# A change to a kernel

A Trainium2 kernel in Tile. Each change is traced through the code before it is run; then its result is given, and at the end why.

## The inputs

From the reference program:

~~~python
D_MODEL = 2048
BATCH = 1
SEQ = 256
DEPTH = 2
GRID_W = 64
HEAD_DIM = 128
NA_HEADS = 4
NA_WIN_ROWS = 8
NA_WIN_COLS = 16
MLA_HEADS = 6
MLA_Q_RANK = 512
MLA_KV_RANK = 256
MLA_NOPE = 128
MLA_ROPE = 64
MLA_V = 128
MLA_Q_BLOCK = 128
ROPE_THETA = 10000.0
SWA_HEADS = 6
SWA_KV_HEADS = 2
SWA_WINDOW = 128
SWA_BLOCK = 128
D_A = NA_HEADS * HEAD_DIM
D_B = MLA_HEADS * MLA_V
D_C = SWA_HEADS * HEAD_DIM
D_MIX = D_A + D_B + D_C
IN_A = 3 * D_A
IN_B = MLA_Q_RANK + MLA_KV_RANK + MLA_ROPE
IN_C = (SWA_HEADS + 2 * SWA_KV_HEADS) * HEAD_DIM
D_IN = IN_A + IN_B + IN_C
D_FF = -(-8 * D_MODEL // (3 * 256)) * 256
DEEPNORM_ALPHA = (2 * DEPTH) ** 0.25
DEEPNORM_BETA = (8 * DEPTH) ** -0.25
LN_EPS = 1e-5
RMS_EPS = 1e-6
NEG_INF = -1e30
kernel_name = "hybrid_parallel_heads_encoder"
_drawn_inputs = setup_inputs
def setup_inputs(seed: int = 0) -> dict:
    key = jax.random.key(seed)
    ks = jax.random.split(key, 20)
    L, D = DEPTH, D_MODEL
    nrm = jax.random.normal
    beta = DEEPNORM_BETA
    col_scale = np.ones((D_IN,), dtype=np.float32)
    col_scale[2 * D_A:3 * D_A] = beta
    v_c0 = IN_A + IN_B + (SWA_HEADS + SWA_KV_HEADS) * HEAD_DIM
    col_scale[v_c0:v_c0 + SWA_KV_HEADS * HEAD_DIM] = beta
    ukv_scale = np.ones((MLA_HEADS, MLA_NOPE + MLA_V), dtype=np.float32)
    ukv_scale[:, MLA_NOPE:] = beta
    ukv_scale = ukv_scale.reshape(-1)
    return {
        "x": nrm(ks[0], (BATCH, SEQ, D), jnp.float32),
        "c": nrm(ks[1], (BATCH, D), jnp.float32),
        "w_ada": nrm(ks[2], (L, D, 6 * D), jnp.float32) * (0.1 * D ** -0.5),
        "b_ada": nrm(ks[3], (L, 6 * D), jnp.float32) * 0.01,
        "w_in": nrm(ks[4], (L, D, D_IN), jnp.float32) * (D ** -0.5) * jnp.asarray(col_scale),
        "na_rpb": nrm(ks[5], (L, NA_HEADS, 2 * NA_WIN_ROWS - 1, 2 * NA_WIN_COLS - 1), jnp.float32) * 0.1,
        "mla_q_norm": 1.0 + 0.02 * nrm(ks[6], (L, MLA_Q_RANK), jnp.float32),
        "mla_kv_norm": 1.0 + 0.02 * nrm(ks[7], (L, MLA_KV_RANK), jnp.float32),
        "mla_w_uq": nrm(ks[8], (L, MLA_Q_RANK, MLA_HEADS * (MLA_NOPE + MLA_ROPE)), jnp.float32) * (MLA_Q_RANK ** -0.5),
        "mla_w_ukv": nrm(ks[9], (L, MLA_KV_RANK, MLA_HEADS * (MLA_NOPE + MLA_V)), jnp.float32) * (MLA_KV_RANK ** -0.5) * jnp.asarray(ukv_scale),
        "swa_sink": nrm(ks[10], (L, SWA_HEADS), jnp.float32) * 0.5,
        "out_norm_g": 1.0 + 0.02 * nrm(ks[11], (L, D_MIX), jnp.float32),
        "w_o": nrm(ks[12], (L, D_MIX, D), jnp.float32) * (D_MIX ** -0.5) * beta,
        "ln1_g": 1.0 + 0.02 * nrm(ks[13], (L, D), jnp.float32),
        "ln1_b": 0.02 * nrm(ks[14], (L, D), jnp.float32),
        "w_gu": nrm(ks[15], (L, D, 2 * D_FF), jnp.float32) * (D ** -0.5),
        "w_down": nrm(ks[16], (L, D_FF, D), jnp.float32) * (D_FF ** -0.5) * beta,
        "ln2_g": 1.0 + 0.02 * nrm(ks[17], (L, D), jnp.float32),
        "ln2_b": 0.02 * nrm(ks[18], (L, D), jnp.float32),
    }
def setup_inputs(seed=0):
    import zlib
    import numpy as np
    out = dict(_drawn_inputs(seed))
    spreads = {}
    factors = {'na_rpb': 3.061,
     'mla_q_norm': 8.0,
     'mla_kv_norm': 6.67,
     'swa_sink': 8.0,
     'out_norm_g': 5.299}
    for name, (base, spread) in spreads.items():
        noise = np.random.default_rng([zlib.crc32(name.encode()), seed]).standard_normal(out[name].shape)
        drawn = base * np.exp(spread * noise) if base else spread * noise
        out[name] = __import__('jax').numpy.asarray(drawn.astype(out[name].dtype))
    for name, factor in factors.items():
        out[name] = (out[name] * factor).astype(out[name].dtype)
    return out
~~~

## The kernel

This version passes the check below. Parts that the changes do not touch are left out, as marked.

~~~python
import math
from contextlib import ExitStack
import numpy as np
import concourse.bass as bass
import concourse.tile as tile
from concourse import mybir
from concourse._compat import with_exitstack
F32 = mybir.dt.float32
F32R = mybir.dt.float32r
AF = mybir.ActivationFunctionType
ALU = mybir.AluOpType
AX = mybir.AxisListType
PSUM = bass.MemoryType.PSUM
P = 128
D = 2048
S = 256
L = 2
KT = D // P
GRID_W = 64
WIN_COLS = 16
A_HEADS = 4
B_HEADS = 6
C_HEADS = 6
C_KV = 2
ROPE = 64
D_FF = 5632
NFF = D_FF // P
FFG = 4
GSZ = NFF // FFG
ALPHA = (2 * L) ** 0.25
LN_EPS = 1e-5
RMS_EPS = 1e-6
BIG = 1e30
SC_AC = 128 ** -0.5
# ... lines 35 to 48 stand in the diff
    wp = ctx.enter_context(tc.tile_pool(name="wp", bufs=1))
    sb = ctx.enter_context(tc.tile_pool(name="sb", bufs=1))
    ps = ctx.enter_context(tc.tile_pool(name="ps", bufs=1, space=PSUM))
    def t2k(name):
        return sb.tile([P, 512], F32, tag="t2k", bufs=T2K, name=name)
    def t2kr(name):
        return sb.tile([P, 512], F32R, tag="t2k", bufs=T2K, name=name)
    def t1k(name):
        return sb.tile([P, S], F32, tag="t1k", bufs=T1K, name=name)
    def tmp(name, tag="tmp", bufs=6):
        return sb.tile([P, S], F32, tag=tag, bufs=bufs, name=name)
    def small(name, n=2):
        return sb.tile([P, n], F32, tag="small", bufs=24, name=name)
    def pg(name):
        return ps.tile([P, 512], F32, tag="g", bufs=4, name=name)
    def pa(tag, bufs, name):
        return ps.tile([P, 512], F32, tag=tag, bufs=bufs, name=name)
    cs = cst.tile([P, NCONST], F32, name="cs")
    ident = cs[:, C_ID:C_ID + P]
    fold = cs[:, C_FOLD:C_FOLD + P]
# ... lines 69 to 74 stand in the diff
    sy.dma_start(out=vec, in_=vecs)
    sy.dma_start(out=cs, in_=consts)
    snk = cst.tile([P, L * C_HEADS], F32, name="snk")
    sy.dma_start(out=snk, in_=sink)
# ... lines 79 to 84 stand in the diff
    ve.memset(eps_ln, LN_EPS)
    eps_rms = cst.tile([P, 1], F32, name="eps_rms")
    ve.memset(eps_rms, RMS_EPS)
    ax = cst.tile([P, KT, S], F32, name="ax")
    def vcol(l, c, n=1):
        return vec[:, l * NVEC + c:l * NVEC + c + n]
    mods = {}
    for l in range(L):
        for part in range(6):
            mods[l, part] = cst.tile([P, KT], F32, name=f"mod{l}_{part}")
# ... lines 95 to 124 stand in the diff
        return i.ins if hasattr(i, "ins") else i
    def after(*ins):
        st = ExitStack()
        for i in ins:
# ... lines 129 to 141 stand in the diff
        c0 = 0
        for i, n in enumerate(splits):
# ... lines 144 to 150 stand in the diff
            res.append((c0, n, hi, lo))
            c0 += n
        def get(c, n):
            for s0, m, hi, lo in res:
                if s0 <= c and c + n <= s0 + m:
                    return hi[:, c - s0:c - s0 + n], lo[:, c - s0:c - s0 + n]
            raise AssertionError
        return get
    def gemm_t(acc, get, c0, X, kts):
        for i, k in enumerate(kts):
            h, lo = get(c0 + i * P, P)
            pe.matmul(acc[:], lhsT=h, rhs=X[k][:], start=(i == 0), stop=False)
            last_mm[0] = raw_ins(pe.matmul(acc[:, :S], lhsT=lo, rhs=X[k][:, :S], start=False,
                                           stop=(i == len(kts) - 1)))
    def gemm_block(accs, src, X, gates=None, lo_eng=None):
# ... lines 166 to 172 stand in the diff
                for i, acc in enumerate(accs):
                    h, lo = get((j * nb + i) * P, P)
                    pe.matmul(acc[:], lhsT=h, rhs=xk[:], start=(k == 0), stop=False)
                    pe.matmul(acc[:, :S], lhsT=lo, rhs=xk[:, :S], start=False, stop=(k == KT - 1))
    def combine(acc, dst, scale=1.0):
        t = tmp(f"cmb{uid[0]}")
        if isinstance(scale, float):
            ac.activation(out=t, in_=acc[:, S:], func=AF.Copy, scale=scale)
        else:
            ac.activation(out=t, in_=acc[:, S:], func=AF.Identity, scale=scale)
        ve.scalar_tensor_tensor(out=dst, in0=acc[:, :S], scalar=scale, in1=t, op0=ALU.mult, op1=ALU.add)
    def split(u, dst):
        ac.activation(out=dst[:, :S], in_=u, func=AF.Copy)
        return ve.tensor_tensor(out=dst[:, S:], in0=u, in1=dst[:, :S].bitcast(F32), op=ALU.subtract)
    def token_stat(sums, n, cols, st):
        for j, s_ in enumerate(sums):
            for h in range(2):
                c = cols[j] + h
                last_mm[0] = raw_ins(pe.matmul(st[:, c:c + 1], lhsT=s_[:, h * P:(h + 1) * P], rhs=n, start=True,
                                               stop=True))
    inv = {}
    for nm in (512, 256, 768, 2048):
        inv[nm] = cst.tile([P, 1], F32, name=f"inv{nm}")
        ve.memset(inv[nm], 1.0 / nm)
    def rms_bcast(sumsq, n, name):
        st = pa("y", 1, f"st_{name}")
        token_stat([sumsq], inv[n], [0], st)
        r = small(f"r_{name}")
        ac.activation(out=r, in_=st[:, 0:2], func=AF.Sqrt, bias=eps_rms[:, 0:1], scale=1.0)
        ve.reciprocal(out=r, in_=r)
        dg = tmp(f"dg_{name}", "dg", 2)
        for h in range(2):
            ve.tensor_scalar(out=dg[:, h * P:(h + 1) * P], in0=ident, scalar1=r[:, h:h + 1], scalar2=None,
                             op0=ALU.mult)
        bc = pa("y", 1, f"bc_{name}")
        pe.matmul(bc[:, :S], lhsT=ones, rhs=dg[:], start=True, stop=True)
        return bc
    def acc_sq(acc_tile, src, first, name):
        if first:
            ac.activation(out=acc_tile, in_=src, func=AF.Square)
        else:
            t = tmp(name)
# ... lines 215 to 220 stand in the diff
        rs = small(f"rs_{name}")
        pp = sb.tile([P, 2, S], F32, tag="pp", bufs=2, name=f"pp_{name}")
        dg = tmp(f"dg_{name}", "dg", 2)
        for t in range(2):
            st = sc[:, t * S:(t + 1) * S]
            if bias is None:
                ve.tensor_reduce(out=mn[:, t:t + 1], in_=st, axis=AX.X, op=ALU.min)
                src = st
            else:
                ve.tensor_tensor_reduce(out=pp[:, t], in0=st, in1=bias(t), op0=ALU.add, op1=ALU.min,
                                        scale=1.0, scalar=3.0e38, accum_out=mn[:, t:t + 1])
                src = pp[:, t]
            if nsink is not None:
                ve.tensor_tensor(out=mn[:, t:t + 1], in0=mn[:, t:t + 1], in1=nsink, op=ALU.min)
            ac.activation(out=pp[:, t], in_=src, func=AF.Exp, scale=-1.0, bias=mn[:, t:t + 1],
                          accum_out=rs[:, t:t + 1])
        if nsink is not None:
            es = small(f"es_{name}")
# ... lines 239 to 247 stand in the diff
                pe.matmul(ptp[:, b * S + t * P:b * S + (t + 1) * P], lhsT=pp[:, t, b * P:(b + 1) * P],
                          rhs=dg[:, t * P:(t + 1) * P], start=True, stop=True)
        pt = sb.tile([P, 512], F32, tag="pts", bufs=2, name=f"pt_{name}")
        ac.activation(out=pt, in_=ptp, func=AF.Copy)
        for b in range(2):
            pe.matmul(yacc, lhsT=V[b][:, vcol0:vcol0 + P], rhs=pt[:, b * S:(b + 1) * S],
                      start=(b == 0), stop=(b == 1))
    def qk_score(q, k):
        def f(sc):
            for t in range(2):
                pe.matmul(sc[:, t * S:(t + 1) * S], lhsT=q[:, t * P:(t + 1) * P], rhs=k[:], start=True, stop=True)
        return f
    def first_x(k):
        ada(2)
        if k % 4 == 0:
            sy.dma_start(out=ax[:, k:k + 4], in_=xT[:, k:k + 4])
        u = tmp(f"u0_{k}")
        ac.activation(out=u, in_=ax[:, k], func=AF.Identity, scale=mods[0, 1][:, k:k + 1],
                      bias=mods[0, 0][:, k:k + 1])
        xk = t2kr(f"X0_{k}")
        split(u, xk)
        po.tensor_scalar(out=ax[:, k], in0=ax[:, k], scalar1=ALPHA, scalar2=None, op0=ALU.mult)
        return xk
    def rms_scale_split(raws, bc, gcol, name):
        res = []
        for i, r in enumerate(raws):
            ve.scalar_tensor_tensor(out=r, in0=r, scalar=gcol(i), in1=bc[:, :S], op0=ALU.mult, op1=ALU.mult)
            y = t2kr(f"{name}_{i}")
            split(r, y)
            res.append(y)
        return res
    def spin(name, n):
        d_ = pa("s", 2, f"spin{name}")
        with after(last_mm[0]):
            for _ in range(n):
                pe.matmul(d_[:], lhsT=xspin[:, :P], rhs=xspin[:], start=True, stop=True)
    def ln_and_next(l, which, s1, s2, last, q1, a1):
        gb = V_LN1G if which == 1 else V_LN2G
        spin(f"a{l}_{which}", 6)
        st = pa("y", 1, f"lnst{l}_{which}")
        token_stat([s1, s2], inv[2048], [0, 2], st)
        spin(f"b{l}_{which}", 6)
        m = sb.tile([P, 8], F32, tag="lnsm", bufs=2, name=f"lnm{l}_{which}")
        ac.activation(out=m[:, 4:6], in_=st[:, 0:2], func=AF.Square)
        ve.tensor_tensor(out=m[:, 4:6], in0=st[:, 2:4], in1=m[:, 4:6], op=ALU.subtract)
        ac.activation(out=m[:, 6:8], in_=m[:, 4:6], func=AF.Sqrt, bias=eps_ln[:, 0:1], scale=1.0)
        ve.reciprocal(out=m[:, 0:2], in_=m[:, 6:8])
# ... lines 295 to 301 stand in the diff
                last_d = raw_ins(ve.tensor_scalar(out=d_, in0=ident, scalar1=m[:, i:i + 1], scalar2=None,
                                                  op0=ALU.mult))
# ... lines 304 to 318 stand in the diff
            return None, None, None
# ... lines 320 to 353 stand in the diff
            if n == 0:
                ac.activation(out=s1, in_=ax[:, n], func=AF.Copy)
                ac.activation(out=s2, in_=ax[:, n], func=AF.Square)
            else:
                q = tmp(f"rq_{name}")
                i1 = ac.activation(out=q, in_=ax[:, n], func=AF.Square)
                (ve if n == KT - 1 else po).tensor_tensor(out=s1, in0=s1, in1=ax[:, n], op=ALU.add)
                d1 = ve.tensor_tensor(out=s2, in0=s2, in1=q, op=ALU.add)
                return raw_ins(d1), raw_ins(i1)
        return None
    allk = list(range(KT))
    made, X, gates = first_x, {}, None
    for l in range(L):
        def w_in_tile(n, dst, scale=1.0):
            get = wload(w_in[l, n], 2048, (1024, 1024))
            acc = pg(f"in{l}_{n}")
            gemm_t(acc, get, 0, X, allk)
            combine(acc, dst, scale)
        def v_proj(src, width, npieces, name):
            acc = [pg(f"v{name}{l}_{h}") for h in range(2)]
            per = KT // npieces
            for p_ in range(npieces):
                get = wload(src[l, p_], 2048, (1024, 1024))
                for j in range(per):
                    k = p_ * per + j
                    hi, lo = get(j * width, width)
                    for h in range(2):
                        xh = X[k][:, h * P:(h + 1) * P]
# ... lines 382 to 385 left out
                        pe.matmul(o, lhsT=xl, rhs=hi, start=False, stop=(k == KT - 1))
                V = []
            for h in range(2):
                v = t2k(f"V{name}{l}_{h}")
                ac.activation(out=v[:, :width], in_=acc[h][:, :width], func=AF.Copy)
                V.append(v)
            return V
        qa = [t1k(f"qa{l}_{h}") for h in range(A_HEADS)]
        ka = [t1k(f"ka{l}_{h}") for h in range(A_HEADS)]
        nba = sb.tile([P, A_HEADS, 384], F32, tag="nba", bufs=1, name=f"nba{l}")
        sy.dma_start(out=nba, in_=rpb[l])
        if l == 0:
            accs = [pg(f"in{l}_{i}") for i in range(4)] + [pa("s", 2, f"in{l}_{i}") for i in (4, 5)]
            accs += [pa("pt", 1, f"in{l}_6"), pa("y", 1, f"in{l}_7")]
        else:
            accs = [pa("s", 2, f"in{l}_{i}") for i in (0, 1)] + [pg(f"in{l}_{i}") for i in (2, 3)]
        def x_of(k):
            X[k] = made(k)
            return X[k]
        gemm_block(accs, w_in[l], x_of, gates, None if l == 0 else (ve, po))
        credit[1] = RATE[l][0]
        for i, acc in enumerate(accs):
            combine(acc, qa[i] if i < A_HEADS else ka[i - A_HEADS], -SC_AC if i < A_HEADS else 1.0)
        for i in range(len(accs), 2 * A_HEADS):
            w_in_tile(i, ka[i - A_HEADS])
        for h in range(A_HEADS):
            nv = nba[:, h].rearrange("p (r c) -> p r c", c=GRID_W)
            ve.scalar_tensor_tensor(out=nv, in0=nv, scalar=-1.0,
                                    in1=maskc.unsqueeze(1).to_broadcast([P, 6, GRID_W]),
                                    op0=ALU.mult, op1=ALU.add)
        Va = v_proj(w_va, 512, 4, "a")
        Y = [None] * KT
        def group(name, heads, run_head, gofs, kofs):
            ys = []
            sq = t1k(f"sq{name}{l}")
            for h in range(heads):
# ... lines 422 to 428 stand in the diff
            for i, y in enumerate(rms_scale_split(ys, bc, lambda i: vcol(l, V_GN + kofs + i), f"Y{name}{l}")):
                Y[kofs + i] = y
        def head_a(h, yacc):
            attend(f"a{l}_{h}", qk_score(qa[h], ka[h]),
                   lambda t: nba[:, h, (2 - 2 * t) * GRID_W:(6 - 2 * t) * GRID_W], None, None, Va, h * P, yacc)
        group("a", A_HEADS, head_a, 0, 0)
        cq = [t1k(f"cq{l}_{i}") for i in range(4)]
        ckv = [t1k(f"ckv{l}_{i}") for i in range(2)]
        kr = t1k(f"kr{l}")
        sqk = t1k(f"sqk{l}")
        sqq = t1k(f"sqq{l}")
        w_in_tile(22, kr)
        ve.tensor_tensor(out=kr, in0=kr, in1=cossin, op=ALU.mult)
        kpp = pa("pt", 1, f"kpp{l}")
        pe.matmul(kpp[:, :S], lhsT=fold, rhs=kr[:], start=True, stop=True)
        kpe = t1k(f"kpe{l}")
        ac.activation(out=kpe, in_=kpp[:, :S], func=AF.Copy)
        for i in range(2):
            w_in_tile(20 + i, ckv[i])
            acc_sq(sqk, ckv[i], i == 0, f"sqkt{l}_{i}")
        for i in range(4):
            w_in_tile(16 + i, cq[i])
            acc_sq(sqq, cq[i], i == 0, f"sqqt{l}_{i}")
        bc = rms_bcast(sqk, 256, f"kv{l}")
        Xkv = rms_scale_split(ckv, bc, lambda i: vcol(l, V_KVN + i), f"Xkv{l}")
        get = wload(w_ukv[l, :, 0:1536], 1536, (768, 768))
        kn = []
        for h in range(B_HEADS):
            acc = pg(f"kn{l}_{h}")
            gemm_t(acc, get, h * 256, Xkv, [0, 1])
            k_ = t1k(f"kn{l}_{h}")
            combine(acc, k_)
            kn.append(k_)
        get = wload(w_ukv[l, :, 1536:3072], 1536, (768, 768))
        vb = sb.tile([P, 2, 768], F32, tag="nba", bufs=1, name=f"vb{l}")
        Vb = [vb[:, h] for h in range(2)]
        for h in range(2):
            for j in range(2):
                acc = pg(f"vb{l}_{h}_{j}")
                o = acc[:, :384]
                for k in range(2):
                    hi, lo = get(k * 768 + j * 384, 384)
                    xh = Xkv[k][:, h * P:(h + 1) * P]
                    xl = Xkv[k][:, S + h * P:S + (h + 1) * P]
                    pe.matmul(o, lhsT=xh, rhs=hi, start=(k == 0), stop=False)
                    pe.matmul(o, lhsT=xh, rhs=lo, start=False, stop=False)
                    pe.matmul(o, lhsT=xl, rhs=hi, start=False, stop=(k == 1))
                ac.activation(out=Vb[h][:, j * 384:(j + 1) * 384], in_=o, func=AF.Copy)
        bc = rms_bcast(sqq, 512, f"q{l}")
        Xq = rms_scale_split(cq, bc, lambda i: vcol(l, V_QN + i), f"Xq{l}")
        qn, qp = [], []
        for g in range(3):
            get = wload(w_uq[l, g], 2048, (1024, 1024))
            for j in range(2):
                h = 2 * g + j
                acc = pg(f"qn{l}_{h}")
                gemm_t(acc, get, (2 * j) * 512, Xq, [0, 1, 2, 3])
                q_ = t1k(f"qn{l}_{h}")
                combine(acc, q_, -SC_B)
                qn.append(q_)
                acc = pg(f"qp{l}_{h}")
                gemm_t(acc, get, (2 * j + 1) * 512, Xq, [0, 1, 2, 3])
                q_ = t1k(f"qp{l}_{h}")
                combine(acc, q_, -SC_B)
                ve.tensor_tensor(out=q_, in0=q_, in1=cossin, op=ALU.mult)
                qp.append(q_)
        qc = [t1k(f"qc{l}_{h}") for h in range(C_HEADS)]
        kc = [t1k(f"kc{l}_{h}") for h in range(C_KV)]
        for h in range(C_KV):
            w_in_tile(14 + h, kc[h])
        for h in range(C_HEADS):
            w_in_tile(8 + h, qc[h], -SC_AC)
        def head_b(h, yacc):
            def score(sc):
                for t in range(2):
                    o = sc[:, t * S:(t + 1) * S]
                    pe.matmul(o, lhsT=qn[h][:, t * P:(t + 1) * P], rhs=kn[h][:], start=True, stop=False)
                    pe.matmul(o, lhsT=qp[h][:, t * P:(t + 1) * P], rhs=kpe[:], start=False, stop=True)
            attend(f"b{l}_{h}", score, None, None, None, Vb, h * P, yacc)
        group("b", B_HEADS, head_b, 0, 4)
# ... lines 509 to 515 stand in the diff
                   Vc, g * P, yacc)
        group("c", C_HEADS, head_c, 0, 10)
        s1 = sb.tile([P, S], F32, tag="s1", bufs=1, name=f"s1_{l}_1")
        s2 = sb.tile([P, S], F32, tag="s2", bufs=1, name=f"s2_{l}_1")
        korder = list(range(KT))
# ... lines 521 to 533 stand in the diff
        head = [pa("s", 2, f"gu{l}_{i // 2}_{i % 2}") for i in (0, 1)] + [pg(f"gu{l}_{i // 2}_{i % 2}") for i in (2, 3)]
        gemm_block(head, w_gu[l], made, gates, (ve, po))
        for g in range(FFG):
            credit[1] = RATE[l][1 if g == 0 else 2]
            H = []
            for j in range(GSZ):
                f = g * GSZ + j
                hs = []
                for w in range(2):
                    if f < 2:
                        acc = head[2 * f + w]
                    else:
                        get = wload(w_gu[l, 2 * f + w], 2048, (1024, 1024))
                        acc = pg(f"gu{l}_{f}_{w}")
                        gemm_t(acc, get, 0, X, allk)
                    u = t1k(f"gu{l}_{f}_{w}")
                    combine(acc, u)
                    hs.append(u)
                ac.activation(out=hs[0], in_=hs[0], func=AF.Silu)
                ve.tensor_tensor(out=hs[1], in0=hs[0], in1=hs[1], op=ALU.mult)
                hk = t2kr(f"H{l}_{f}")
                split(hs[1], hk)
                H.append(hk)
            c1 = (GSZ + 1) // 2
            need(l, 5)
            credit[1] = RATE[l][2]
            for n in range(KT):
                if g == FFG - 1 and n == KT - 5:
                    if l + 1 < L:
                        need(l + 1, 0)
                        need(l + 1, 1)
                    credit[1] = 0.0
# ... lines 566 to 572 stand in the diff
    a = np.asarray(a)
    return a.reshape(-1, P).T
def _lhs_tiles(w):
    k, n = w.shape
    t = w.reshape(k // P, P, n // P, P).transpose(2, 1, 0, 3)
    return np.ascontiguousarray(t).reshape(n // P, P, k)
def _k_outer(t):
    n = t.shape[0]
    return t.reshape(n, P, KT, P).transpose(1, 2, 0, 3).reshape(P, n, D).transpose(1, 0, 2).copy()
def _pack(inp):
    f = {k: np.asarray(v) for k, v in inp.items()}
# ... lines 584 to 589 stand in the diff
        for nm in ("b_ada", "ln1_g", "ln1_b", "ln2_g", "ln2_b", "mla_q_norm", "mla_kv_norm", "out_norm_g"):
            vecs.append(_feature_cols(f[nm][l]))
    a["vecs"] = np.ascontiguousarray(np.concatenate(vecs, axis=1))
    nrel = 2 * WIN_COLS - 1
    pad = np.zeros((L, A_HEADS, 15, 2 * GRID_W - 1), np.float32)
    lo = GRID_W - WIN_COLS
    pad[..., lo:lo + nrel] = f["na_rpb"]
    rel = np.arange(GRID_W)[None, :] - np.arange(GRID_W)[:, None] + GRID_W - 1
    toep = pad[..., rel]
    halves = [toep[:, :, 5 - j:11 - j].transpose(0, 3, 1, 2, 4) for j in range(2)]
    a["rpb"] = np.ascontiguousarray(np.concatenate(halves, axis=1)).reshape(L, P, A_HEADS, 384)
    a["sink"] = np.ascontiguousarray(np.broadcast_to(f["swa_sink"].reshape(1, L * C_HEADS), (P, L * C_HEADS)))
    con = np.zeros((P, NCONST), np.float32)
    con[:, C_ID:C_ID + P] = np.eye(P)
    con[:, C_FOLD:C_FOLD + P] = np.tile(np.eye(ROPE), (2, 2))
    half = ROPE // 2
    invf = np.float32(10000.0) ** (-np.arange(half, dtype=np.float32) / np.float32(half))
    ang = np.arange(S, dtype=np.float32)[None, :] * invf[:, None].astype(np.float32)
    co, si = np.cos(ang), np.sin(ang)
    con[:, C_CS:C_CS + S] = np.concatenate([co, co, -si, si], axis=0)
    col = np.arange(GRID_W)
    c0 = np.clip(col - WIN_COLS // 2, 0, GRID_W - WIN_COLS)
# ... lines 612 to 621 stand in the diff
        w = f["w_in"][l]
        b0, c0_ = 1536, 1536 + 832
        kr = w[:, b0 + 768:b0 + 832]
        krs = np.concatenate([kr, kr[:, half:], kr[:, :half]], axis=1)
        wt = np.concatenate([w[:, 0:1024], w[:, c0_:c0_ + 1024], w[:, b0:b0 + 768], krs], axis=1)
        t = _lhs_tiles(wt)
        nb = 8 if l == 0 else 4
        t[:nb] = _k_outer(t[:nb])
        w_in.append(t)
        va = w[:, 1024:1536].reshape(4, 4, P, 512).transpose(0, 2, 1, 3)
        w_va.append(va.reshape(4, P, 2048))
        vc = w[:, c0_ + 1024:c0_ + 1280].reshape(2, 8, P, 256).transpose(0, 2, 1, 3)
        w_vc.append(vc.reshape(2, P, 2048))
        uq = f["mla_w_uq"][l].reshape(512, B_HEADS, 192)
        pe_ = uq[:, :, 128:]
        uq = np.concatenate([uq, pe_[:, :, half:], pe_[:, :, :half]], axis=2).reshape(512, B_HEADS * 256)
        t = _lhs_tiles(uq).reshape(3, 4, P, 512).transpose(0, 2, 1, 3)
        w_uq.append(t.reshape(3, P, 2048))
        ukv = f["mla_w_ukv"][l].reshape(256, B_HEADS, 256)
        kn = _lhs_tiles(np.ascontiguousarray(ukv[:, :, :128]).reshape(256, 768)).transpose(1, 0, 2).reshape(P, 1536)
        vv = np.ascontiguousarray(ukv[:, :, 128:]).reshape(2, P, 768).transpose(1, 0, 2).reshape(P, 1536)
        w_ukv.append(np.concatenate([kn, vv], axis=1))
        wo = f["w_o"][l].reshape(KT, P, D)[korder].reshape(D, D)
        w_o.append(_lhs_tiles(wo))
        g = _lhs_tiles(f["w_gu"][l]).reshape(2, NFF, P, D)
        g = np.ascontiguousarray(g.transpose(1, 0, 2, 3)).reshape(2 * NFF, P, D)
        g[:4] = _k_outer(g[:4])
        w_gu.append(g)
        d = f["w_down"][l].reshape(FFG, GSZ, P, KT, P).transpose(0, 3, 2, 1, 4)
        w_dn.append(d.reshape(FFG, KT, P, GSZ * P))
    for nm, ls in (("w_in", w_in), ("w_va", w_va), ("w_vc", w_vc), ("w_uq", w_uq), ("w_ukv", w_ukv),
# ... lines 653 to 659 stand in the diff
    from concourse.bass_utils import run_bass_kernel_spmd
    packed = _pack(inputs)
    nc = bacc.Bacc("TRN2", target_bir_lowering=False, num_devices=1)
    arrays, args = {}, []
    for nm in _ORDER:
        arr = packed[nm]
        arrays[f"in_{nm}"] = arr
        args.append(nc.dram_tensor(f"in_{nm}", arr.shape, mybir.dt.from_np(arr.dtype), kind="ExternalInput").ap())
    args.append(nc.dram_tensor("out_0", _OUT, F32, kind="ExternalOutput").ap())
    with tile.TileContext(nc) as tc:
        tile_encoder(tc, *args)
    r = run_bass_kernel_spmd(nc, [arrays], core_ids=[0])
    o = np.asarray(r.results[0]["out_0"])
    return np.ascontiguousarray(o.transpose(2, 1, 0)).reshape(1, S, D)
~~~

## The check

Each version is built for the chip and then run in the instruction-level simulator with its race detector on. The run must end, and the outputs must be finite and agree with the reference within bounds. A version can fail by a data race, a semaphore race, a deadlock, NaN or inf, wrong values, a read of memory that it has not written, or a refusal by the build. The simulator fills memory that was never written with NaN and refuses most reads of bytes that still belong to an earlier tile. Tile gives a tile its slot at its first write; tiles of one tag take their slots in the order in which the code first writes them, while other ready work may be reordered; a deadlock over slots is found when the kernel is built.

## Change 1, to the kernel above

~~~diff
--- before.py
+++ after.py
@@ -35,14 +35,16 @@
 SC_B = 192 ** -0.5
 NVEC = 96 + 64 + 4 + 2 + 16
 T2K, T1K = 28, 24
-RATE = ((1.3, 0.8, 0.5), (0.6, 0.4, 0.4))
+DEFER = 3
+RATE = ((0.19, 0.15, 0.1), (0.12, 0.08, 0.08))
 V_ADA, V_LN1G, V_LN1B, V_LN2G, V_LN2B = 0, 96, 112, 128, 144
 V_QN, V_KVN, V_GN = 160, 164, 166
-C_ID, C_FOLD, C_CS, C_MASK, C_ONES = 0, 128, 256, 512, 576
-NCONST = 704
+C_ID, C_FOLD, C_CS, C_MASK, C_ONES, C_DIST = 0, 128, 256, 512, 576, 704
+NCONST = 1088
+SLOPES = [float(np.float32(2.0 ** (-8.0 * (i + 1) / C_HEADS))) for i in range(C_HEADS)]
 @with_exitstack
-def tile_encoder(ctx: ExitStack, tc: tile.TileContext, xT, cB, w_ada, vecs, rpb, sink, consts,
-                 alibi, w_in, w_va, w_vc, w_uq, w_ukv, w_o, w_gu, w_dn, out):
+def tile_encoder(ctx: ExitStack, tc: tile.TileContext, xT, cB, cC, w_ada, w_adag, vecs, rpb, sink, consts,
+                 w_in, w_va, w_vc, w_uq, w_ukv, w_o, w_gu, w_dn, out):
     nc = tc.nc
     pe, ve, ac, po, sy = nc.tensor, nc.vector, nc.scalar, nc.gpsimd, nc.sync
     cst = ctx.enter_context(tc.tile_pool(name="cst", bufs=1))
@@ -69,6 +71,7 @@
     cossin = cs[:, C_CS:C_CS + S]
     maskc = cs[:, C_MASK:C_MASK + GRID_W]
     ones = cs[:, C_ONES:C_ONES + P]
+    dist = cs[:, C_DIST:C_DIST + 384]
     cond = cst.tile([P, D], F32, name="cond")
     sy.dma_start(out=cond, in_=cB)
     vec = cst.tile([P, L * NVEC], F32, name="vec")
@@ -79,6 +82,9 @@
     nsnk = cst.tile([P, L * C_HEADS], F32, name="nsnk")
     ve.tensor_scalar(out=nsnk, in0=snk, scalar1=-1.0, scalar2=None, op0=ALU.mult)
     ac.activation(out=cond, in_=cond, func=AF.Silu)
+    condc = cst.tile([P, KT], F32, name="condc")
+    sy.dma_start(out=condc, in_=cC)
+    ac.activation(out=condc, in_=condc, func=AF.Silu)
     xspin = cst.tile([P, 512], F32R, name="xspin")
     ac.activation(out=xspin, in_=cond[:, :512], func=AF.Copy)
     eps_ln = cst.tile([P, 1], F32, name="eps_ln")
@@ -95,30 +101,62 @@
     gate = [None]
     last_mm = [None]
     ada_pending = ([(0, p, k) for k in range(KT) for p in (1, 0)]
-                   + [(0, p, k) for p in (2, 4, 3, 5) for k in range(KT)]
+                   + [(0, 2, k) for k in range(KT)]
+                   + [(0, p, k) for k in range(KT) for p in (4, 3)]
+                   + [(0, 5, k) for k in range(KT)]
                    + [(1, p, k) for p in (1, 0, 2, 4, 3, 5) for k in range(KT)])
     def ada_finish(l, part, c0, n):
         m = mods[l, part][:, c0:c0 + n]
         b = vcol(l, V_ADA + part * KT + c0, n)
         plus = 0.0 if part in (0, 3) else 1.0
         ve.scalar_tensor_tensor(out=m, in0=m, scalar=plus, in1=b, op0=ALU.add, op1=ALU.add)
+    rows = [None]
+    def ada_pe(k):
+        w = wp.tile([P, D], F32, tag="raw", bufs=4, name=f"adag_{k}")
+        sy.dma_start(out=w, in_=w_adag[k])
+        if k == 0:
+            rows[0] = pg("adag")
+        for j in range(4):
+            pe.matmul(rows[0][32 * j:32 * j + 1, :], lhsT=condc[:, k:k + 1], rhs=w[:, 512 * j:512 * (j + 1)],
+                      start=(k == 0), stop=(k == KT - 1))
+        if k < KT - 1:
+            return
+        row = sb.tile([P, 512], F32, tag="pts", bufs=2, name="adagrow")
+        col = pa("y", 1, "adagcol")
+        for j in range(4):
+            ac.activation(out=row[32 * j:32 * j + 1, :], in_=rows[0][32 * j:32 * j + 1, :], func=AF.Copy)
+        for j in range(KT):
+            p0, c0 = 32 * (j // 4), (j % 4) * P
+            pe.matmul(col[:, j:j + 1], lhsT=row[p0:p0 + 1, c0:c0 + P], rhs=ones[p0:p0 + 1, 0:1], start=True,
+                      stop=True)
+        g_ = mods[0, 2]
+        ve.scalar_tensor_tensor(out=g_[:], in0=col[:, :KT], scalar=1.0, in1=vcol(0, V_ADA + 2 * KT, KT),
+                                op0=ALU.add, op1=ALU.add)
     def ada(n):
         for _ in range(n):
             if not ada_pending:
                 return
             l, part, k = ada_pending.pop(0)
+            if (l, part) == (0, 2):
+                ada_pe(k)
+                continue
             w = wp.tile([P, D], F32, tag="raw", bufs=4, name=f"ada{l}_{part}_{k}")
             sy.dma_start(out=w, in_=w_ada[l, part * KT + k])
             with after(gate[0]):
                 ve.tensor_tensor_reduce(out=w, in0=w, in1=cond, op0=ALU.mult, op1=ALU.add, scale=1.0,
                                         scalar=0.0, accum_out=mods[l, part][:, k:k + 1])
-            if l == 0 and part < 2:
+            if l == 0 and part in (0, 1, 3, 4):
                 ada_finish(l, part, k, 1)
             elif k == KT - 1:
                 ada_finish(l, part, 0, KT)
     credit = [0.0, 0.0]
-    def need(l, part):
-        while any(a[:2] == (l, part) for a in ada_pending):
+    def need(l, part, k=KT - 1):
+        while (l, part, k) in ada_pending:
+            ada(1)
+    def pace(us):
+        credit[0] += credit[1] * us
+        while credit[0] >= 1.0:
+            credit[0] -= 1.0
             ada(1)
     uid = [0]
     def raw_ins(i):
@@ -129,13 +167,10 @@
             if i is not None:
                 st.enter_context(tc.issue_after(i))
         return st
-    def wload(src, cols, splits, gates=None, lo_eng=None):
+    def wload(src, cols, splits, gates=(), lo_eng=None):
         uid[0] += 1
         u = uid[0]
-        credit[0] += credit[1]
-        while credit[0] >= 1.0:
-            credit[0] -= 1.0
-            ada(1)
+        pace(5.2 * cols / 2048)
         raw = wp.tile([P, 2048], F32, tag="raw", bufs=4, name=f"raw{u}")
         sy.dma_start(out=raw[:, :cols], in_=src)
         res = []
@@ -144,7 +179,7 @@
             hi = wp.tile([P, 1024], F32R, tag="hi", bufs=4, name=f"hi{u}_{i}")
             lo = wp.tile([P, 1024], F32R, tag="lo", bufs=4, name=f"lo{u}_{i}")
             eng = lo_eng[i] if lo_eng else ve
-            with after(*(gates[i] if gates else ())):
+            with after(*gates):
                 ac.activation(out=hi[:, :n], in_=raw[:, c0:c0 + n], func=AF.Copy)
                 eng.tensor_tensor(out=lo[:, :n], in0=raw[:, c0:c0 + n], in1=hi[:, :n].bitcast(F32),
                                   op=ALU.subtract)
@@ -166,7 +201,8 @@
         nb = len(accs)
         per = KT // nb
         for p_ in range(nb):
-            get = wload(src[p_], 2048, (1024, 1024), gates if p_ == 0 else None, lo_eng)
+            g_ = gates[min(p_, 1)] if gates else ()
+            get = wload(src[p_], 2048, (1024, 1024), g_, lo_eng if p_ else None)
             for j in range(per):
                 k = p_ * per + j
                 xk = X(k)
@@ -215,6 +251,7 @@
             ac.activation(out=t, in_=src, func=AF.Square)
             po.tensor_tensor(out=acc_tile, in0=acc_tile, in1=t, op=ALU.add)
     def attend(name, score, bias, nsink, sinkcol, V, vcol0, yacc):
+        pace(3.0)
         sc = pa("s", 2, f"s_{name}")
         score(sc)
         mn = small(f"mn_{name}")
@@ -239,9 +276,8 @@
             ac.activation(out=es, in_=mn, func=AF.Exp, scale=1.0, bias=sinkcol)
             ve.tensor_tensor(out=rs, in0=rs, in1=es, op=ALU.add)
         ve.reciprocal(out=rs, in_=rs)
-        for t in range(2):
-            ve.tensor_scalar(out=dg[:, t * P:(t + 1) * P], in0=ident, scalar1=rs[:, t:t + 1], scalar2=None,
-                             op0=ALU.mult)
+        ve.tensor_scalar(out=dg[:, :P], in0=ident, scalar1=rs[:, 0:1], scalar2=None, op0=ALU.mult)
+        ac.activation(out=dg[:, P:], in_=ident, func=AF.Copy, scale=rs[:, 1:2])
         ptp = pa("pt", 1, f"ptp_{name}")
         for b in range(2):
             for t in range(2):
@@ -295,7 +331,8 @@
         ve.scalar_tensor_tensor(out=m[:, 2:4], in0=st[:, 0:2], scalar=-1.0, in1=m[:, 0:2],
                                 op0=ALU.mult, op1=ALU.mult)
         dg = sb.tile([P, 512], F32, tag="pts", bufs=2, name=f"lndg{l}_{which}")
-        bc = pa("pt", 1, f"lnbc{l}_{which}")
+        bcr = pa("pt", 1, f"lnbr{l}_{which}")
+        bcn = pa("y", 1, f"lnbn{l}_{which}")
         for i in range(4):
             d_ = dg[:, i * P:(i + 1) * P]
             if i < 2:
@@ -304,15 +341,15 @@
             else:
                 last_a = raw_ins(ac.activation(out=d_, in_=ident, func=AF.Copy, scale=m[:, i:i + 1]))
             if i % 2 == 1:
-                last_mm[0] = raw_ins(pe.matmul(bc[:, (i - 1) * P:(i + 1) * P], lhsT=ones,
+                last_mm[0] = raw_ins(pe.matmul((bcr if i == 1 else bcn)[:, :S], lhsT=ones,
                                                rhs=dg[:, (i - 1) * P:(i + 1) * P], start=True, stop=True))
         spin(f"c{l}_{which}", 7)
-        gates = [(q1, a1), (last_d, last_a)]
+        gates = [(q1, a1), ()]
         if last:
             for k in range(KT):
                 t = tmp(f"lt{l}_{which}_{k}")
-                ve.tensor_tensor(out=t, in0=ax[:, k], in1=bc[:, :S], op=ALU.mult)
-                ve.tensor_tensor(out=t, in0=t, in1=bc[:, S:], op=ALU.add)
+                ve.tensor_tensor(out=t, in0=ax[:, k], in1=bcr[:, :S], op=ALU.mult)
+                ve.tensor_tensor(out=t, in0=t, in1=bcn[:, :S], op=ALU.add)
                 ac.activation(out=ax[:, k], in_=t, func=AF.Identity, scale=vcol(l, gb + k), bias=vcol(l, gb + KT + k))
                 if k % 2 == 1:
                     sy.dma_start(out=out[:, k - 1:k + 1], in_=ax[:, k - 1:k + 1])
@@ -320,34 +357,52 @@
         sc_, sh_ = (mods[l, 4], mods[l, 3]) if which == 1 else (mods[l + 1, 1], mods[l + 1, 0])
         cf = cst.tile([P, 4, KT], F32, tag="cf", bufs=2, name=f"cf{l}_{which}")
         lg, lb = vcol(l, gb, KT), vcol(l, gb + KT, KT)
-        po.tensor_tensor(out=cf[:, 0], in0=lg, in1=sc_[:], op=ALU.mult)
-        po.tensor_tensor(out=cf[:, 1], in0=lb, in1=sc_[:], op=ALU.mult)
-        po.tensor_tensor(out=cf[:, 1], in0=cf[:, 1], in1=sh_[:], op=ALU.add)
+        def coef(k0, n):
+            a_, b_ = cf[:, 0, k0:k0 + n], cf[:, 1, k0:k0 + n]
+            po.tensor_tensor(out=a_, in0=lg[:, k0:k0 + n], in1=sc_[:, k0:k0 + n], op=ALU.mult)
+            po.tensor_tensor(out=b_, in0=lb[:, k0:k0 + n], in1=sc_[:, k0:k0 + n], op=ALU.mult)
+            po.tensor_tensor(out=b_, in0=b_, in1=sh_[:, k0:k0 + n], op=ALU.add)
+        by_k = l == 0 and which == 1
+        if not by_k:
+            coef(0, KT)
         po.tensor_scalar(out=cf[:, 2], in0=lg, scalar1=ALPHA, scalar2=None, op0=ALU.mult)
         po.tensor_scalar(out=cf[:, 3], in0=lb, scalar1=ALPHA, scalar2=None, op0=ALU.mult)
         Xn = {}
         def make(k):
+            if by_k:
+                need(l, 4, k)
+                need(l, 3, k)
+                coef(k, 1)
             t = tmp(f"lt{l}_{which}_{k}")
-            ve.tensor_tensor(out=t, in0=ax[:, k], in1=bc[:, :S], op=ALU.mult)
-            ve.tensor_tensor(out=t, in0=t, in1=bc[:, S:], op=ALU.add)
+            ve.tensor_tensor(out=t, in0=ax[:, k], in1=bcr[:, :S], op=ALU.mult)
+            ve.tensor_tensor(out=t, in0=t, in1=bcn[:, :S], op=ALU.add)
             u = tmp(f"lu{l}_{which}_{k}")
-            ac.activation(out=u, in_=t, func=AF.Identity, scale=cf[:, 0, k:k + 1], bias=cf[:, 1, k:k + 1])
             xk = t2kr(f"X{l}_{which}_{k}")
-            i_ = split(u, xk)
+            g_, b_ = cf[:, 0, k:k + 1], cf[:, 1, k:k + 1]
+            if k < 2:
+                ac.activation(out=xk[:, :S], in_=t, func=AF.Identity, scale=g_, bias=b_)
+                ve.tensor_scalar(out=u, in0=t, scalar1=g_, scalar2=b_, op0=ALU.mult, op1=ALU.add)
+                i_ = ve.tensor_tensor(out=xk[:, S:], in0=u, in1=xk[:, :S].bitcast(F32), op=ALU.subtract)
+            else:
+                ac.activation(out=u, in_=t, func=AF.Identity, scale=g_, bias=b_)
+                i_ = split(u, xk)
             po.tensor_scalar(out=ax[:, k], in0=t, scalar1=cf[:, 2, k:k + 1], scalar2=cf[:, 3, k:k + 1],
                              op0=ALU.mult, op1=ALU.add)
+            if k == 1:
+                gates[1] = (raw_ins(i_),)
             if k == KT - 1:
                 gate[0] = raw_ins(i_)
             Xn[k] = xk
             return xk
         return make, Xn, gates
     def residual(l, acc, n, gate_, s1, s2, final, name):
-        t = tmp(f"rt_{name}")
-        ac.activation(out=t, in_=acc[:, S:], func=AF.Identity, scale=gate_)
         if final and n == KT - 1:
-            ve.scalar_tensor_tensor(out=ax[:, n], in0=acc[:, :S], scalar=gate_, in1=ax[:, n], op0=ALU.mult, op1=ALU.add)
-            ve.tensor_tensor(out=ax[:, n], in0=ax[:, n], in1=t, op=ALU.add)
+            for o in (0, S):
+                ve.scalar_tensor_tensor(out=ax[:, n], in0=acc[:, o:o + S], scalar=gate_, in1=ax[:, n],
+                                        op0=ALU.mult, op1=ALU.add)
         else:
+            t = tmp(f"rt_{name}")
+            ac.activation(out=t, in_=acc[:, S:], func=AF.Identity, scale=gate_)
             po.tensor_tensor(out=ax[:, n], in0=ax[:, n], in1=t, op=ALU.add)
             ve.scalar_tensor_tensor(out=ax[:, n], in0=acc[:, :S], scalar=gate_, in1=ax[:, n], op0=ALU.mult, op1=ALU.add)
         if final:
@@ -422,7 +477,7 @@
                 yp = pa("y", 1, f"y{name}{l}_{h}")
                 run_head(h, yp[:, :S])
                 y = t1k(f"yr{name}{l}_{h}")
-                ve.tensor_copy(out=y, in_=yp[:, :S])
+                ac.activation(out=y, in_=yp[:, :S], func=AF.Copy)
                 acc_sq(sq, y, h == 0, f"ysq{name}{l}_{h}")
                 ys.append(y)
             bc = rms_bcast(sq, heads * P, f"{name}{l}")
@@ -509,7 +564,7 @@
         Vc = v_proj(w_vc, 256, 2, "c")
         def head_c(h, yacc):
             nb = sb.tile([P, 384], F32, tag="nbc", bufs=2, name=f"nbc{l}_{h}")
-            sy.dma_start(out=nb, in_=alibi[h])
+            po.tensor_scalar(out=nb, in0=dist, scalar1=SLOPES[h], scalar2=None, op0=ALU.mult)
             g = h // (C_HEADS // C_KV)
             attend(f"c{l}_{h}", qk_score(qc[h], kc[g]), lambda t: nb[:, (1 - t) * P:(1 - t) * P + S],
                    nsnk[:, l * C_HEADS + h:l * C_HEADS + h + 1], snk[:, l * C_HEADS + h:l * C_HEADS + h + 1],
@@ -521,13 +576,14 @@
         need(l, 2)
         for n in range(KT):
             if n == KT - 4:
-                need(l, 3)
-                need(l, 4)
+                need(l, 3, KT - 1 if l else KT - 1 - DEFER)
                 credit[1] = 0.0
             get = wload(w_o[l, n], 2048, (1024, 1024))
             acc = pg(f"o{l}_{n}")
             gemm_t(acc, get, 0, [Y[k] for k in korder], allk)
-            lastr = residual(l, acc, n, mods[l, 2][:, n:n + 1], s1, s2, True, f"o{l}_{n}")
+            r_ = residual(l, acc, n, mods[l, 2][:, n:n + 1], s1, s2, True, f"o{l}_{n}")
+            if n == KT - 2:
+                lastr = r_
         made, X, gates = ln_and_next(l, 1, s1, s2, False, *lastr)
         s1 = sb.tile([P, S], F32, tag="s1", bufs=1, name=f"s1_{l}_2")
         s2 = sb.tile([P, S], F32, tag="s2", bufs=1, name=f"s2_{l}_2")
@@ -566,7 +622,9 @@
                 get = wload(w_dn[l, g, n], GSZ * P, (c1 * P, (GSZ - c1) * P))
                 acc = pg(f"dn{l}_{g}_{n}")
                 gemm_t(acc, get, 0, H, list(range(GSZ)))
-                lastr = residual(l, acc, n, mods[l, 5][:, n:n + 1], s1, s2, g == FFG - 1, f"dn{l}_{g}_{n}")
+                r_ = residual(l, acc, n, mods[l, 5][:, n:n + 1], s1, s2, g == FFG - 1, f"dn{l}_{g}_{n}")
+                if n == KT - 2:
+                    lastr = r_
         made, X, gates = ln_and_next(l, 2, s1, s2, l == L - 1, *lastr)
 _OUT = (P, KT, S)
 def _feature_cols(a):
@@ -584,6 +642,8 @@
     a = {}
     a["xT"] = np.ascontiguousarray(f["x"][0].T.reshape(KT, P, S).transpose(1, 0, 2))
     a["cB"] = np.ascontiguousarray(np.broadcast_to(f["c"].reshape(1, D), (P, D)))
+    a["cC"] = np.ascontiguousarray(f["c"].reshape(KT, P).T)
+    a["w_adag"] = np.ascontiguousarray(f["w_ada"][0][:, 2 * D:3 * D]).reshape(KT, P, D)
     a["w_ada"] = np.ascontiguousarray(f["w_ada"].transpose(0, 2, 1)).reshape(L, 96, P, D)
     vecs = []
     for l in range(L):
@@ -612,10 +672,9 @@
     inside = (col[None, :] >= c0[:, None]) & (col[None, :] < c0[:, None] + WIN_COLS)
     con[:, C_MASK:C_MASK + GRID_W] = np.tile(np.where(inside, 0.0, BIG), (2, 1))
     con[:, C_ONES:C_ONES + P] = 1.0
+    dist = np.abs(np.arange(P)[:, None] - (np.arange(384)[None, :] - P)).astype(np.float32)
+    con[:, C_DIST:C_DIST + 384] = np.where(dist <= P, dist, np.float32(1e34))
     a["consts"] = con
-    dist = np.abs(np.arange(P)[:, None] - (np.arange(384)[None, :] - P)).astype(np.float32)
-    slopes = np.array([2.0 ** (-8.0 * (i + 1) / C_HEADS) for i in range(C_HEADS)], dtype=np.float32)
-    a["alibi"] = np.where(dist[None] <= P, slopes[:, None, None] * dist[None], np.float32(BIG)).astype(np.float32)
     w_in, w_va, w_vc, w_uq, w_ukv, w_o, w_gu, w_dn = [], [], [], [], [], [], [], []
     korder = list(range(KT))
     for l in range(L):
@@ -653,7 +712,7 @@
                    ("w_o", w_o), ("w_gu", w_gu), ("w_dn", w_dn)):
         a[nm] = np.ascontiguousarray(np.stack(ls))
     return a
-_ORDER = ["xT", "cB", "w_ada", "vecs", "rpb", "sink", "consts", "alibi", "w_in", "w_va", "w_vc", "w_uq",
+_ORDER = ["xT", "cB", "cC", "w_ada", "w_adag", "vecs", "rpb", "sink", "consts", "w_in", "w_va", "w_vc", "w_uq",
           "w_ukv", "w_o", "w_gu", "w_dn"]
 def kernel(**inputs):
     import concourse.bacc as bacc
~~~

### Trace

1. Hunks in order.
- Constants: `DEFER`, new `RATE`, `C_DIST`, `NCONST` 1088, `SLOPES`; `cC`, `w_adag` replace `alibi`.
- `dist` view of `cs`; new `condc` [128,16].
- `ada_pending` reordered; `ada_pe` (tags raw, g, pts, y); `need` per k; `pace`.
- `wload`/`gemm_block`: gates per piece, `lo_eng` None on piece 0.
- `attend`: `pace(3.0)`; right half of `dg` by ScalarE Copy with pointer scale.
- `ln_and_next`: `bc` split into `bcr` (pt) and `bcn` (y); `coef` per k; `make` k<2 path; `gates[1]`.
- `residual`: final tile by two VectorE ops. `group`: copy on ScalarE. `head_c`: `nb` by GpSimd.
- w_o loop: `need(l, 3, 12)` for l=0; `lastr` at n=14. Packing of `cC`, `w_adag`, `dist`.

2. Where do the `ada_pe` items land? `first_x` calls `ada(2)` 16 times and consumes the 32 items of parts 1 and 0; `credit[1]` is 0.0 until `credit[1] = RATE[l][0]` = 0.19. A 2048-column `wload` then adds 0.988, an `attend` 0.57, a 1536-column one 0.741. For l=0 `len(accs)` is 8, so no `w_in_tile` follows.
- `v_proj` a, four loads: credit 0.988 (none), 1.976 (k0), 1.964 (k1), 1.952 (k2), leaving 0.952.
- Four attends: 1.522 (k3), 1.092 (k4), 0.662, 1.232 (k5), leaving 0.232.
- Seven `w_in_tile`: k6 to k12, leaving 0.148.
- Two w_ukv loads: 0.889, 1.630 (k13).
- w_uq g=0: 1.618 (k14); g=1: 1.606 (k15).

3. Tag g, bufs 4: `rows[0]` lives from k0 to k15. Can the remaining three slots run out? In `v_proj` both `acc` tiles are first written in piece 0, before k0, so three are live. Later the `w_in_tile`, `kn`, `vb`, `qn`, `qp` accumulators are each drained by `combine` or a copy straight after. At most three live tiles in `v_proj`, two elsewhere plus overlap; each drain depends on nothing written later. No cycle.

4. Tag raw: `adag_k` is read only by its four matmuls, which need `condc` (written by DMA, then Silu, at the start) and the `rows[0]` slot. It frees once those four matmuls have finished.

5. Accumulation in `rows[0]`. The four outputs are partitions 0, 32, 64, 96 of one bank, each 512 fp32 wide, one bank. Does `start=(k == 0)` of j=1 clear j=0's bits? The Trainium skill, PSUM — Partial Sum Buffer, states that the cleared region is the bank times the quadrants written, and that groups in different quadrants of one bank are independent. Each j has its own quadrant. All four use K=128 from partition 0, so they differ by column tile only, which may share a bank. No other tile shares this bank while it lives. Sums hold.

6. Values of `rows[0]`: `condc[p,k] = silu(c[k*128+p])`, `w_adag[k][p, f] = w_ada[0][k*128+p, 2D+f]`; row 32j holds features 512j to 512j+511. The copies write `row[32j]` for exactly the partitions later read. For j=5: p0=32, c0=128, features 640 to 767, which is column 5 in the `_feature_cols` layout. The +1.0 matches `plus` for part 2.

7. The k15 tail: `col = pa("y", 1, "adagcol")`, one [128,512] tile, one bank. The loop writes `col[:, j:j + 1]` with `lhsT=row[p0:p0 + 1, c0:c0 + P]`, `rhs=ones[p0:p0 + 1, 0:1]`. K=1, M=128.
- j=0 to 3: p0=0, row tile 0.
- j=4 to 7: p0=32; j=8 to 11: p0=64; j=12 to 15: p0=96.
The Trainium skill, TensorE: Matmul & The Clock Gate, says the row tile comes from the operands' start partition (0/32/64/96 are legal) and that matmuls in distinct row groups run concurrently. All sixteen write all 128 partitions of the same bank. Is anything between j=3 and j=4? They write different columns, so no data dependency; j=4 waits only on the ScalarE copy of `row[32]`, which says nothing about j=3 finishing. Tile gives two TensorE instructions queue order only. The PSUM page states that different row tiles may not access one bank at the same time and that software must synchronise them; it records collisions or wrong sums for such writes. No line orders j=3/4, 7/8 or 11/12. This is a PSUM bank conflict that exists in the program on every schedule, met in layer 0 at w_uq g=1.

8. Does `start=True` on each column harm `col`? It clears bits, not data, and nothing accumulates; columns 0 to 15 are each written once and `col[:, :KT]` reads only those. Tag y at that point: `bc_q` has been read by `rms_scale_split`, traced earlier, so the slot frees. Tag pts is idle between groups.

9. `bcn` on tag y, bufs 1, follows `st`. `st` is read by the Square, the subtract and the `m[:, 2:4]` op, all before the `dg` writes feeding `bcn`'s matmul. `bcn` is then read by `make(0..15)`. In `gemm_block` after LN the accumulators are s and g only (`head`, and the l=1 branch); `ada_pe` is finished. No other y tile is wanted until `bcn` dies. `bcr` = rstd, `bcn` = −mean·rstd, the same halves as before.

10. Deferred mods. `need(0, 3, 12)` requires everything through (0,4,12),(0,3,12); `ada_finish` now runs per column for parts 3 and 4. `make(13)` calls `need(l,4,13)`, `need(l,3,13)`, then `coef(13,1)`, which reads single columns already finished. For l=1 the order 4 then 3 lets `need(1,3,15)` cover part 4 too. `need(l + 1, 0)` with default k=15 still drains each part.

11. Gates. Piece 0 waits on (q1, a1) from n=14's residual; those precede in code. `gates[1]` is set in `make(1)`, inside piece 0 (per=4), before piece 1 reads it. `after` adds same-engine edges to earlier instructions only, so the edges by themselves form no cycle.

12. Operands. The ScalarE Copy with `scale=rs[:, 1:2]` writes `dg[:, P:]`, disjoint from VectorE's half, `rs` read after the reciprocal. `residual` ops take one PSUM input each. `po.tensor_scalar` for `nb` reads SBUF only; 1e34 times a slope under 1 stays finite and exp of its negative is 0. In `make` k<2, hi is written as F32R by ScalarE and lo = u − hi, so hi+lo equals u.

13. SBUF growth: `cs` +1536 bytes, `condc` under 128 bytes per partition. The total is not formed here.

14. Weighing. Steps 2 to 6 and 8 to 12 close. The one standing fault is step 7: sixteen matmuls from four row tiles into the single bank of `adagcol` with only queue order between them. A refusal of the one-partition operands at build would come earlier, but their start partitions are legal tile positions, so it ranks lower. The forecast is a PSUM bank conflict reported as a race in layer 0.

Verdict before the run: it fails with a data race (chance of passing: 22 in 100).

### Result

The version failed with a data race.

~~~text
PsumBankConflict: PSUM bank conflict (core 0): PE WRITE(adagcol_1667) and the earlier PE WRITE(adagcol_1667) both use PSUM bank 7, partitions 0-31, and nothing orders them: the earlier instruction is PE instruction #772 and engine PE is only synchronized with PE instructions through #762. PSUM collision: two Tensor Engine matmuls from different row tiles (stationary operands at SBUF partitions 0 and 32, tiling mode 32x128) write the same PSUM bank quadrant (partitions 0-127 and 0-127) without ordering. The PE array runs different row tiles of one tiling mode concurrently; on trn2 this is NRT error 1004 (PSUM_COLLISION) at 4 or more fp32 columns per matmul and silently wrong sums at 1-2 columns.
Prior Instruction I-1675 :  PE Matmult out=[dt.float32@adagcol_1667_set+3:[[512, 128], [1, 1]]] in=[dt.float32@cs_67_set+576:[[1088, 1], [1, 1]], dt.float32@adagrow_1666_set+384:[[512, 1], [1, 128]]] start_tensor_calc=True stop_tensor_calc=True tile_size=(32, 128) tile_position=(0, 0) 
Current Instruction I-1676 :  PE Matmult wait:S[Activation_49]>=159 out=[dt.float32@adagcol_1667_set+4:[[512, 128], [1, 1]]] in=[dt.float32@cs_67_set+35392:[[1088, 1], [1, 1]], dt.float32@adagrow_1666_set+16384:[[512, 1], [1, 128]]] start_tensor_calc=True stop_tensor_calc=True tile_size=(32, 128) tile_position=(32, 0) 
~~~

## Trying a fix

Step 7 found it: instruction #772 (I-1675) is j=3, row tile 0, `adagcol` column 3; I-1676 is j=4, row tile 32, column 4. PE is synchronized only through #762. Using all 128 rows of a zeroed `row`, with `ident` columns selecting the feature row, removes the differing row tiles.

~~~diff
--- before.py
+++ after.py
@@ -123,4 +123,5 @@
             return
         row = sb.tile([P, 512], F32, tag="pts", bufs=2, name="adagrow")
+        ve.memset(row, 0.0)
         col = pa("y", 1, "adagcol")
         for j in range(4):
@@ -128,6 +129,5 @@
         for j in range(KT):
             p0, c0 = 32 * (j // 4), (j % 4) * P
-            pe.matmul(col[:, j:j + 1], lhsT=row[p0:p0 + 1, c0:c0 + P], rhs=ones[p0:p0 + 1, 0:1], start=True,
-                      stop=True)
+            pe.matmul(col[:, j:j + 1], lhsT=row[:, c0:c0 + P], rhs=ident[:, p0:p0 + 1], start=True, stop=True)
         g_ = mods[0, 2]
         ve.scalar_tensor_tensor(out=g_[:], in0=col[:, :KT], scalar=1.0, in1=vcol(0, V_ADA + 2 * KT, KT),
~~~

All sixteen column matmuls now have K=128 from partition 0, so queue order suffices in the `adagcol` bank. The `memset` prevents a read of bytes that still belong to an earlier tile; the four copies follow it, and each `ident` column selects exactly row p0. No tile is added. The four `rows[0]` outputs differ only by column tile. What remains is a later fault hidden by the stop in layer 0, chiefly in the new LayerNorm gates or per-column coefficients, but their traced dependencies close. Chance of passing: 87 in 100.

The patched version passed the check.

The pass confirms the repaired version as a whole; the patched version was not run on a chip. The patch cures the fault: all sixteen column matmuls use one row tile, so no two row tiles meet in the `adagcol` bank. It keeps `ada_pe` and gives up the separate row groups: each matmul reads all 128 rows of `row`, so it now waits on all four ScalarE copies. The printed code shows no other place to mend.

## Why change 1 failed

The rule is in the Trainium skill, PSUM — Partial Sum Buffer: different row tiles may not write one bank at the same time, and software must order them. Before the change no such matmul existed; part 2 of layer 0 went through `tensor_tensor_reduce` and `ada_finish`. The result on a chip could be wrong: the page records silently wrong sums for such matmuls one or two columns wide, here in the gate `mods[0, 2]` (chip not run).

The trace in hindsight. Step 7 decided it, with the real cause. The credit count of step 2 recomputes: 0.952, 0.232, 0.148, then k15 at 1.606. Step 3 rested partly on the left-out matmul lines of `v_proj`, and step 13 left the SBUF total unformed. The first result settles both, and step 14's doubt: the build found no slot deadlock, had space, and accepted the one-partition operands. That run did not reach a check of the values; the patched version's pass bears out step 6's layout together with the accumulation of step 5 and the hunks of steps 9 to 12. The trace named no second fault, and none showed.

To carry over. When a change adds matmuls whose operands start at different SBUF partitions (0, 32, 64, 96), list which PSUM bank and quadrant each writes. Two from different row tiles of one tiling mode into one bank and quadrant conflict even on disjoint columns unless synchronization orders them; their order in the queue alone does not.
